# A change to a kernel

A Trainium2 kernel in raw Bass. Each change is traced through the code before it is run; then its result is given, and at the end why.

## The inputs

From the reference program:

~~~python
D_MODEL = 1024
BATCH = 1
SEQ = 256
DEPTH = 2
EPS = 1e-6
ROPE_THETA = 10000.0
D_FF = 2816
GDN_HEADS = 4
GDN_DK = 128
GDN_DV = 128
GDN_CONV = 4
GDN_CHUNK = 64
RET_HEADS = 4
RET_DK = 64
RET_DV = 128
RET_CHUNK = 64
DIL_HEADS = 4
DIL_DH = 128
DIL_PATTERNS = ((128, 1), (512, 4), (2048, 16))
DIFF_HEADS = 4
DIFF_DK = 64
DIFF_DV = 128
Q_BLOCK = 128
GDN_QK_W = GDN_HEADS * GDN_DK
GDN_V_W = GDN_HEADS * GDN_DV
GDN_CONV_W = 2 * GDN_QK_W + GDN_V_W
RET_QK_W = RET_HEADS * RET_DK
RET_V_W = RET_HEADS * RET_DV
IN0_SPLITS = (GDN_CONV_W, GDN_V_W, GDN_HEADS, GDN_HEADS, RET_QK_W, RET_QK_W, RET_V_W, RET_V_W)
IN0_W = sum(IN0_SPLITS)
MIX0_W = GDN_V_W + RET_V_W
DIL_W = DIL_HEADS * DIL_DH
DIFF_QK_W = DIFF_HEADS * 2 * DIFF_DK
DIFF_V_W = DIFF_HEADS * DIFF_DV
IN1_SPLITS = (DIL_W, DIL_W, DIL_W, DIFF_QK_W, DIFF_QK_W, DIFF_V_W)
IN1_W = sum(IN1_SPLITS)
MIX1_W = DIL_W + DIFF_V_W
MEM_LEN = 256
GROUP_WIDTH = D_MODEL // 2
D_MIX = 3 * GROUP_WIDTH
MOBA_HEAD_DIM = 64
def setup_inputs(seed=0):
    out = dict(first_inputs(seed))
    for name, value in second_inputs(seed + 1).items():
        if name != "x":
            out[name + "_2"] = value
    return out
def setup_inputs(seed=0):
    import zlib
    import numpy as np
    out = dict(_drawn_inputs(seed))
    spreads = {}
    factors = {'l0_ffn1_norm': 3.757,
     'l0_gdn_norm': 5.034,
     'l0_ffn2_norm': 6.21,
     'l1_ffn1_norm': 6.699,
     'l1_mix_norm': 3.939,
     'l1_lambda_q1': 5.287,
     'l1_lambda_k1': 7.792,
     'l1_lambda_q2': 4.146,
     'l1_lambda_k2': 7.163,
     'l1_diff_norm': 6.354,
     'l1_ffn2_norm': 8.0,
     'norm_g_2': 4.076,
     'moba_q_norm_2': 8.0,
     'moba_k_norm_2': 8.0,
     'hgrn_lb_logits_2': 3.26,
     'hgrn_o_norm_2': 6.318,
     'mem_norm_g_2': 8.0,
     'mem_q_norm_2': 8.0,
     'mem_k_norm_2': 8.0}
    for name, (base, spread) in spreads.items():
        noise = np.random.default_rng([zlib.crc32(name.encode()), seed]).standard_normal(out[name].shape)
        drawn = base * np.exp(spread * noise) if base else spread * noise
        out[name] = jnp.asarray(drawn.astype(out[name].dtype))
    for name, factor in factors.items():
        out[name] = (out[name] * factor).astype(out[name].dtype)
    return out
~~~

## The kernel

This version passes the check below. Parts that the changes do not touch are left out, as marked.

~~~python
import math
from contextlib import ExitStack
import numpy as np
import concourse.bass as bass
from concourse import mybir
F32 = mybir.dt.float32
F32R = mybir.dt.float32r
I32 = mybir.dt.int32
U32 = mybir.dt.uint32
ALU = mybir.AluOpType
ACT = mybir.ActivationFunctionType
AX = mybir.AxisListType.X
P = 128
SEQ = 256
TILES = SEQ // P
D = 1024
DC = D // P
# ... lines 18 to 22 left out
SLOTS = 3
# ... lines 24 to 29 left out
COUNTS = [("ffn0", 3 * UPS), ("in0", 14), ("out0", 4), ("ffn1", 3 * UPS), ("ffn2", 3 * UPS),
          ("in1", 12), ("out1", 4), ("ffn3", 3 * UPS), ("mem0", 4), ("in2_0", 20), ("out2_0", 6),
          ("mem1", 4), ("in2_1", 20), ("out2_1", 6)]
BASE = {}
PANELS = 0
for _name, _n in COUNTS:
    BASE[_name] = PANELS
    PANELS += _n
N_OF = dict(COUNTS)
# ... lines 39 to 53 left out
def tables():
# ... lines 55 to 59 left out
    def swap(n, half, signs=True, width=None):
# ... lines 61 to 66 left out
    def rope(dim):
# ... lines 68 to 82 left out
    cos64, sin64 = rope(64)
# ... lines 84 to 91 left out
    half = 8
# ... lines 93 to 118 left out
TABLE_W = max(t.shape[1] for t in TABLES[1:])
RESIDUALS = {"mix0": "ffn0", "ffn1": "out0", "ffn2": "ffn1", "mix1": "ffn2", "ffn3": "out1", "final": "ffn3",
# ... lines 121 to 127 stand in the diff
    return [[(engine, kind, (units[r - lag],)) for engine, kind, lag in steps if 0 <= r - lag < len(units)]
            for r in range(len(units) + max(lag for _, _, lag in steps))]
def lagged(steps, units):
    return sum(rounds(steps, units), [])
def merge(*chains):
    return [sum((c[i] for c in chains if i < len(c)), []) for i in range(max(map(len, chains)))]
def weave(chain, pieces, places):
    out, rest = [], []
    pieces = sorted(zip(places, range(len(pieces)), pieces))
# ... lines 137 to 157 left out
NORM_COLS = [("pe", "cn_sum", 1), ("act", "cn_sq", 0), ("act", "cn_rstd", 1), ("dve", "cn_use", 1)]
# ... lines 159 to 162 left out
ROPE = [("pe", "swap", 0), ("dve", "rope", 0)]
# ... lines 164 to 179 left out
    before = RESIDUALS.get(tag)
# ... lines 181 to 191 left out
    before = RESIDUALS.get(tag, "")
# ... lines 193 to 195 left out
def panel_steps(name, extra=None, start=0, stop=None):
    return sum(panel_list(name, extra, start, stop), [])
# ... lines 198 to 235 left out
def delta_rounds():
# ... lines 237 to 241 left out
    out += [both(("pe", "kk"), ("dve", "a_low")) + [("act", "silu", ("in0", 9)), ("act", "logs", ())],
# ... lines 243 to 245 left out
    doubling = [both(("pe", "turn_m"), ("act", "t_rows"), ("pool", "corner", 0))]
    for s in range(3):
# ... lines 248 to 263 stand in the diff
        out += [[], [("act", "f_ln2", (l,)), ("dve", "f_log2", (l,))]]
    out += [[("act", "k_gate", (l,)), ("dve", "cum_f", (l,))], [("pe", "diagonal", (l,)), ("dve", "diagonal_in", (l,))]]
# ... lines 266 to 295 left out
def late_splits(name):
    n = BASE[name] + N_OF[name]
    return splits(n + 1, n + 2)
# ... lines 299 to 309 left out
    return sum((columns(tag, b) for b in range(PAIRS)), [])
def scaled(tag):
    return sum(([("dve", "norm_x", (tag, b))] + columns(tag, b) for b in range(PAIRS)), [])
def order():
# ... lines 314 to 324 left out
    for p, (product, evacuate, *late) in enumerate(panel_list("in0", None, 0, 6)):
        out.append(("pe", "ab_mm", ()) if p == 1 else product)
        if p == 0:
            out += [("pe", "norm_sum", ("mix0",)), ("act", "rstd", ("mix0",))]
        his, los = [[x for x in late if x[0] == e] for e in ("act", "dve")]
        out += [evacuate] + his + [("act", "tap", (p,))]
        if p == 1:
            out += [("pe", "rstd_rows", ("mix0",)), ("dve", "rstd_cols", ("mix0",)), ("dve", "ab_scale", ()), ("act", "ab_exp", ()),
                    ("dve", "ab", ()), ("act", "softplus", ()), ("dve", "g", ())]
# ... lines 334 to 341 stand in the diff
    out += first[1:] + second[1:] + [("pe", "lam_sum", ()), ("pe", "rstd_rows", ("mix1",)), ("dve", "rstd_cols", ("mix1",))]
    out += others[0] + [("dve", "ropes_scaled", ()), ("act", "lam_exp", ()), ("dve", "lam", ())] + others[1]
    load, *stats = mem_norm(0)
    out += [s for s in stats if s[1] != "turn_x"]
    out += weave(rounds(ROPE, [("r64b", g) for g in (0, 2, 1, 3)]), panel_list("in1", None, 4, 8), range(4))
    ropes = [[(e, k, (("r128", g),)) for g in pair for e, k, _ in ROPE] for pair in ((0, 2), (1, 3))]
    heads = rounds(SCORES_FIRST, [("dif", h) for h in range(4)] + [("dil", h) for h in range(4)])
    pair = lambda *steps: [(e, k, (("fo", g),)) for e, k in steps for g in (0, 1)]
# ... lines 350 to 378 left out
            out += panel_steps("out2_1")
    for t in range(TILES):
        for half in range(2):
# ... lines 382 to 391 left out
def at(engine, kind, *args):
    return COUNT_AT[engine, kind, args]
def build(nc, x_in, mem_in, pos_in, panels, gains, small_in, tab0, tab1, tab2, tab3, out):
    with ExitStack() as ctx:
# ... lines 396 to 403 left out
        act_two = sb("act_two", [P, 12, 2, SEQ], F32R)
        act_hi, act_lo = act_two[:, :, 0], act_two[:, :, 1]
        g_two = sb("g_two", [P, 4, 2, SEQ], F32R)
        pair = sb("pair", [P, 2048])
# ... lines 408 to 412 left out
        table = sb("table", [P, TABLE_W])
# ... lines 414 to 418 left out
        ps = ctx.enter_context(nc.psum_tensor("ps", [P, 8, 512], F32))
# ... lines 420 to 426 left out
        def tab(s, name):
            a, n = PLACES[s][name]
            return table[:, a:a + n]
# ... lines 430 to 432 left out
        def region(a, *shape):
            n = int(np.prod(shape))
            v = work[:, a:a + n]
            if len(shape) == 2:
                return v.rearrange("p (a b) -> p a b", a=shape[0])
            if len(shape) == 3:
                return v.rearrange("p (a b c) -> p a b c", a=shape[0], b=shape[1])
            return v
        def grid(ap, a):
            return ap.rearrange("p (a b) -> p a b", a=a)
# ... lines 443 to 451 left out
        rqk = region(7216, 4, SEQ)
# ... lines 453 to 462 left out
        m_mat = region(14384, TILES, 4, P)
        v_beta = region(0, TILES, 4, P)
# ... lines 465 to 471 stand in the diff
        dv = region(3072, TILES, 512)
        dqk = region(7168, 8, SEQ)
# ... lines 474 to 498 left out
        half_mean, rstd, sumsq = stat[:, 0:2], stat[:, 2:4], stat[:, 98:102]
# ... lines 500 to 510 left out
        pe_done, act_done, dve_done, pool_done = (done[e] for e in ("pe", "act", "dve", "pool"))
        act_chain, dve_chain = sem("act_chain"), sem("dve_chain")
        panel_loaded = [sem(f"panel_loaded_{i}") for i in range(SLOTS)]
        panel_hi, panel_lo, panel_used = sem("panel_hi"), sem("panel_lo"), sem("panel_used")
# ... lines 515 to 517 left out
        first_hi, first_lo = sem("first_hi"), sem("first_lo")
# ... lines 519 to 522 left out
        loads = ["gains", "const"] + [a[0] for e, k, a in ORDER if k == "load"]
        loaded = {n: sem(f"loaded_{n}") for n in loads}
        stored = sem("stored")
        bank_ready = sem("bank_ready")
        def evac(name, k):
# ... lines 528 to 534 stand in the diff
            ropes["r64b", g] = (dqk[:, 2 * g:2 * g + 2], tab(2, "swap64"), tab(2, "cos64"), tab(2, "sin64"), 6 + g // 2,
                                evac("in1", g))
            for l in range(2):
                unit_ = ((f"mq{l}", f"mk{l}")[g // 2], g % 2)
                ropes[unit_] = (mo_qk[:, 2 * g:2 * g + 2], tab(3, "swapp"), cos_a, sin_a, 2 + g // 2, ("dve", "cn_use", unit_))
        rope_list = [a for e, k, a in ORDER if k == "swap"]
# ... lines 541 to 589 left out
        def score_bank(unit, m, back=False):
# ... lines 591 to 621 left out
                dest[f"in2_{l}", 6 + k] = (blocks(mo_qk, k), "cols", ACT.Copy)
        for k in range(6):
# ... lines 624 to 637 stand in the diff
        def blocks_again(k):
            return g_two[:, 0:4] if k == 2 else act_two[:, 8:12]
# ... lines 640 to 646 stand in the diff
            return gain_c[:, c, GAINS.index(tag):GAINS.index(tag) + 1]
        def slot_of(tag, c):
            return (FIRST_SLOT.get(tag, 0) + c) % 12
        def turned(tag, b):
            if tag == "mem0":
                return ps[:, b]
            return ps[:, (0 if tag == "ffn0" else 4) + b]
        def rows_of(tag):
            return mem0_rows if tag == "mem0" else xn_rows
        def column_of(tag, c):
            if tag == "ffn0" or tag.startswith("mem"):
                return turned(tag, c // 2)[:, SEQ * (c % 2):SEQ * (c % 2) + SEQ], ("pe", "turn_x", tag, c // 2)
# ... lines 659 to 677 left out
        def of(j, const, step):
            return const if j is None else j * step + const
        def steps(engine, handlers):
            for e, kind, args in ORDER:
                if e == engine:
                    handlers[kind](*args)
        def delta_bank(t, i):
            return (0, 1, 2, 6, 7, 3)[3 * t + i]
        def out_block(l, b):
            first = (FIRST_SLOT[f"pre{l}"] + (b if b < 4 else b - 4)) % 12
# ... lines 688 to 700 left out
        def _(sp):
# ... lines 702 to 709 left out
            def load_panel(n):
                if n >= SLOTS:
                    sp.wait_ge(panel_lo, n - SLOTS + 1)
                s, (kind, i, b) = n % SLOTS, part_of(n)
                if kind in ("early", "late"):
                    a = 0 if kind == "early" else D // 2
                    for m in range(2):
                        to = raw[:, s, 1024 * m:1024 * m + 1024].rearrange("p (c d) -> p c d", c=2)
                        low = panels[b + 6 * i + 3 * m + 4].rearrange("p (c d) -> p c d", c=2)
# ... lines 719 to 724 stand in the diff
        @block.gpsimd
        def _(pool):
            def load(tag):
                if tag == "tab1":
                    pool.wait_ge(panel_used, 2)
# ... lines 730 to 736 left out
            def corner(s, t):
                pool.wait_ge(dve_done, at("dve", "base16", t))
                pool.wait_ge(pe_done, at("pe", "double_y", s - 1, t) if s else at("pe", "pow4", t))
                nc.gpsimd.tensor_tensor(pw_n[:, t], a_low[:, t], spread(tab(1, ("e16", "e32", "e64")[s]), 4), ALU.mult).then_inc(pool_done, 1)
# ... lines 741 to 747 left out
            def add(tag, b):
                pool.wait_ge(act_done, at("act", "sq", tag, b))
                if b > 1:
                    pool.wait_ge(pool_done, at("pool", "add", tag, b - 1))
                nc.gpsimd.tensor_tensor(pair[:, 0:512], pair[:, 0:512], pair[:, 512 * b:512 * b + 512], ALU.add).then_inc(pool_done, 1)
            def store(t, half):
# ... lines 754 to 760 left out
        def _(pe):
# ... lines 762 to 777 left out
            def up(slot, bank, form, n, j=None, step=0, parts=(0, 1), slots=range(DC)):
                pe.wait_ge(panel_lo, of(j, n + 1, step))
# ... lines 780 to 782 left out
                if parts[-1] == 1:
                    ins.then_inc(panel_used, 1)
            def up_by_column(slot, bank, form, n, tag):
                pe.wait_ge(panel_lo, n + 1)
                if tag.startswith("mem"):
                    pe.wait_ge(dve_done, at("dve", "x_lo", tag, 7 if tag == "mem0" else 3))
# ... lines 789 to 792 left out
                ins.then_inc(panel_used, 1)
            def up_two(slot, bank, n, j=None, step=0, slots=range(DC), tag=None, columns=range(DC)):
                if n > 1:
                    pe.wait_ge(panel_lo, of(j, n + 1, step))
                for c in columns:
                    if n < 2 and c % 2 == 0:
                        pe.wait_ge(first_lo if c < DC - 2 else panel_lo, 3 * n + c // 2 + 1 if c < DC - 2 else n + 1)
                    if tag:
                        pe.wait_ge(dve_done, at("dve", "x_lo", tag, c))
                    w = [weight(slot, c, P * half, P, UPW) for half in (0, 1)]
                    for half in (0, 1):
                        pe.matmul(grid(ps[:, bank + half], 2), w[half][0], act_two[:, slots[c]], start=c == 0, stop=False)
                    for half in (0, 1):
# ... lines 806 to 821 stand in the diff
                    for half in range(2):
                        for c in range(2):
                            l = [a[:, c, P * t:P * t + P] for a in parts]
                            ins = three(ps[:, 2 * t + half], l, weight(slot, c, 512 * half, 512, D),
                                        first and c == 0, last and c == 1)
                        if last and (t, half) != (TILES - 1, 1):
                            ins.then_inc(bank_ready, 1)
                ins.then_inc(panel_used, 1)
            def gate_first(f, b):
# ... lines 831 to 835 left out
            def down_half(f, p, upper, g, quarters, first, last):
                n = BASE[f"ffn{f}"] + p
                for d in range(4):
                    bank = 4 * upper + d
# ... lines 840 to 851 left out
            def ffn(f):
                b, c = BASE[f"ffn{f}"], f * UPS
                for p in range(2, FFN_LOOP):
                    kind, i = FFN_PARTS[p]
                    if kind == "gate":
                        if gate_bank(f, i - 1) == 4:
                            pe.wait_ge(gate_added, c + i)
# ... lines 859 to 866 stand in the diff
                            pe.wait_ge(dve_done, at("dve", "keep_x", PAIRS - 1))
                        pe.wait_ge(panel_lo, b + p + 1)
                        pe.wait_ge(gate_ready, c + 2 * i + 2)
                        down_half(f, p, 0, [blocks_of(2 * i), blocks_of(2 * i + 1)], range(4), i == 0, False).then_inc(panel_used, 1)
            def up_first(f):
                n = BASE[f"ffn{f}"] + 1
                up_two(n % SLOTS, up_bank(f, 0), n, slots=[slot_of(f"ffn{f}", i) for i in range(DC)])
            def ffn_down(f, p):
                kind, i = FFN_PARTS[p]
                c = f * UPS
                pe.wait_ge(panel_lo, BASE[f"ffn{f}"] + p + 1)
                if kind == "both":
                    pe.wait_ge(gate_ready, c + UPS)
                    down_half(f, p, 0, [blocks_of(UPS - 1)], (0, 2), False, True)
                    down_half(f, p, 1, [blocks_of(UPS - 1)], (1, 3), False, False).then_inc(panel_used, 1)
                else:
                    g = [blocks_of(2 * i), blocks_of(2 * i + 1)]
                    if i in AGAIN.values():
# ... lines 885 to 907 stand in the diff
                    tag = {"in0": "mix0", "in1": "mix1", "in2_0": "pre0", "in2_1": "pre1"}.get(name, name)
                    if k >= 2:
                        e, *read = evac(name, k - 2)
                        pe.wait_ge(done[e], at(e, *read))
                    elif name.startswith("in2"):
                        pe.wait_ge(act_done, at("act", "evacuate", "mem" + name[-1], k + 2))
                    if k:
                        up(n % SLOTS, bank_of(name, k), dest[name, k][1], n, parts=parts, slots=[slot_of(tag, i) for i in range(DC)])
                    else:
# ... lines 917 to 922 stand in the diff
                n = len(GAINS)
                for c in range(DC):
                    ins = pe.transpose(ps[:, 7, n * c:n * c + n], gain_rows[:, P * c:P * c + P], ident[0:n, 0:n])
                ins.then_inc(pe_done, 1)
            def turn_x(tag, b):
# ... lines 928 to 931 left out
                if tag == "mem0":
                    pe.wait_ge(dve_done, at("dve", "residual", "ffn3", b // 2))
                if tag == "mem1":
                    pe.wait_ge(dve_done, at("dve", "gate_out", ("matt0", 1)))
# ... lines 936 to 940 left out
            def turn_back(b):
                if b < 2:
                    pe.wait_ge(act_done, at("act", "cn_rstd", ("sq1", b)))
# ... lines 944 to 950 left out
            def norm_sum(tag):
                pe.wait_ge(pool_done, at("pool", "add", tag, PAIRS - 1))
# ... lines 953 to 956 left out
                pe.matmul(o, cst("ones"), pair[:, SEQ:2 * SEQ], start=False, stop=True).then_inc(pe_done, 1)
            def rstd_rows(tag):
                pe.wait_ge(act_done, at("act", "rstd", tag))
# ... lines 960 to 962 left out
            def ab_mm():
                n = BASE["in0"] + 1
                pe.wait_ge(dve_done, at("dve", "residual", "ffn0", 3))
                pe.wait_ge(dve_done, at("dve", "wab_lo"))
                pe.wait_ge(panel_lo, n + 1)
# ... lines 968 to 972 left out
                used.then_inc(panel_used, 1)
# ... lines 974 to 993 left out
            def turn_k():
# ... lines 995 to 1027 left out
            def double_y(s, t):
# ... lines 1029 to 1032 left out
                else:
                    pe.wait_ge(dve_done, at("dve", "doubled", s - 1, t))
                heads(ps[:, delta_bank(t, 0)], lambda h: pw_n[:, t, h], lambda h: m_mat[:, t, h]).then_inc(pe_done, 1)
            def double(s, t):
# ... lines 1037 to 1041 left out
            def u(t):
                if t == 0:
                    pe.wait_ge(dve_done, at("dve", "doubled", 2, 1))
                else:
                    pe.wait_ge(dve_done, at("dve", "v_less"))
                heads(ps[:, t], lambda h: m_mat[:, t, h], lambda h: v_beta[:, t, h]).then_inc(pe_done, 1)
            def state_mm():
                pe.wait_ge(act_done, at("act", "v_new", 0))
                heads(ps[:, 0], lambda h: k_dec[:, h], lambda h: v_new[:, 0, h]).then_inc(pe_done, 1)
            def from_state():
                pe.wait_ge(act_done, at("act", "state_copy"))
                heads(ps[:, 1], lambda h: qk[:, 4 + h, tok(1)], lambda h: state[:, h]).then_inc(pe_done, 1)
            def delta_out(g):
                pe.wait_ge(act_done, at("act", "v_new", 1))
                pe.wait_ge(dve_done, at("dve", "q_decayed"))
# ... lines 1057 to 1062 left out
            def ret_scores(h):
                pe.wait_ge(dve_done, at("dve", "rope", ("r64", 1)))
                if h >= 2:
                    pe.wait_ge(dve_done, at("dve", "ret_decay", h - 2))
                r = slice(64 * (h % 2), 64 * (h % 2) + 64)
                q, k = rqk[r, h // 2], rqk[r, 2 + h // 2]
                pe.matmul(ps[:, 2 + h % 2, 0:SEQ], k[:, 0:P], q, start=True, stop=True)
                pe.matmul(ps[:, 2 + h % 2, SEQ:384], k[:, P:SEQ], q[:, P:SEQ], start=True, stop=True).then_inc(pe_done, 1)
            def weighted(o, v0, v1, first, second, full=False):
                pe.matmul(o, v0, first, start=True, stop=False, skip_group_check=True)
# ... lines 1073 to 1080 stand in the diff
                if rope_index[unit] >= 2:
                    pe.wait_ge(dve_done, at("dve", "rope", rope_list[rope_index[unit] - 2][0]))
                for t_ in ("tab1", "tab2", "tab3"):
                    if unit[0] in {"tab1": ("r64",), "tab2": ("r128", "r64b"), "tab3": ("mq0", "mk0", "mq1", "mk1")}[t_]:
# ... lines 1085 to 1090 stand in the diff
                pe.wait_ge(act_done, at("act", "cn_sq", unit))
                if unit[0] in ("mq0", "mq1") and unit[1] == 0:
                    pe.wait_ge(dve_done, at("dve", "level_in", int(unit[0][2]), 7))
                if unit[0] == "fo":
                    pe.wait_ge(dve_done, at("dve", "mask_max", ("dil", 3)))
                if unit[0][:2] == "sq":
                    pe.wait_ge(act_done, at("act", "evacuate", "in2_" + unit[0][2], 18 + unit[1]))
                pe.matmul(ps[:, bank], ones, sq[norm_index[unit] % 2], start=True, stop=True).then_inc(pe_done, 1)
            def scores(unit):
# ... lines 1100 to 1102 left out
                if unit[0].startswith("moba") and unit[1] < 2:
                    pe.wait_ge(act_done, at("act", "cn_rstd", ("ho" + unit[0][4], 1)))
# ... lines 1105 to 1107 left out
                for m, (q, k) in enumerate(maps):
                    bank = ps[:, score_bank(unit, m)]
# ... lines 1110 to 1113 left out
            def turn_p(unit):
# ... lines 1115 to 1118 left out
                p, bank = probs[:, i % 2, 0], ps[:, 2 + i % 2]
# ... lines 1120 to 1128 left out
            def attend(unit):
# ... lines 1130 to 1132 left out
                if unit in (("dil", 0), ("dil", 2)):
                    pe.wait_ge(act_done, at("act", "evacuate", "in1", 11))
                if unit[0].startswith("moba") and unit[1] == 0:
                    pe.wait_ge(dve_done, at("dve", "cn_use", ("ho" + unit[0][4:], 1)))
                    pe.wait_ge(act_done, at("act", "evacuate", "in2_" + unit[0][4:], 19))
                if unit[0].startswith("matt") and unit[1] == 0:
                    pe.wait_ge(dve_done, at("dve", "gate_out", ("moba" + unit[0][4:], 1)))
# ... lines 1140 to 1161 left out
            def hgrn_out(l, g):
                pe.wait_ge(dve_done, at("dve", "level_in", l, 7))
                for i in range(2):
                    h, o = 2 * g + i, ps[:, 6 + g, SEQ * i:SEQ * i + SEQ]
                    v0, v1 = ih[:, 0, P * h:P * h + P], ih[:, 1, P * h:P * h + P]
                    pe.matmul(o[:, 0:P], v0, h_s[:, 0, h], start=True, stop=True)
# ... lines 1168 to 1174 stand in the diff
                         "from_state": from_state, "delta_out": delta_out, "ret_scores": ret_scores, "ret_out": ret_out,
                         "swap": swap, "cn_sum": cn_sum, "scores": scores, "turn_p": turn_p, "attend": attend,
                         "lam_sum": lam_sum, "diagonal": diagonal, "level": level, "hgrn_out": hgrn_out})
        @block.scalar
        def _(act):
# ... lines 1180 to 1184 left out
            def split_hi(n, j=None, step_=0):
                s = n % SLOTS
                act.wait_ge(panel_loaded[s], 16 * loads_of(n))
                if n >= SLOTS:
                    act.wait_ge(panel_used, of(j, n - SLOTS + 1, step_))
                nc.scalar.activation(w_hi[:, s], raw[:, s], ACT.Copy).then_inc(panel_hi, 1)
            def half_hi(n, part):
                s, h = n % SLOTS, PANEL // 2
                if part == 0:
                    act.wait_ge(panel_loaded[s], 16 * loads_of(n))
                    act.wait_ge(panel_used, n - SLOTS + 1)
                c = slice(h * part, h * part + h)
                nc.scalar.activation(w_hi[:, s, c], raw[:, s, c], ACT.Copy).then_inc(panel_hi if part else upper_hi, 1)
            def first_hi_(n, b):
                c = slice(QUARTER * b, QUARTER * b + QUARTER)
                act.wait_ge(first_loaded[n][b], 16)
                nc.scalar.activation(w_hi[:, n, c], raw[:, n, c], ACT.Copy).then_inc(first_hi if b < PAIRS - 1 else panel_hi, 1)
            def ffn(f):
# ... lines 1203 to 1210 left out
            def again_hi(f, k):
                p = next(p for p, part in enumerate(FFN_PARTS) if AGAIN.get(part) == k)
                act.wait_ge(panel_used, BASE[f"ffn{f}"] + p + 1)
# ... lines 1214 to 1225 left out
            def row_rstd(tag, t):
                step(nc.scalar.activation(rstd[:, t:t + 1], sumsq[:, 2 * t + 1:2 * t + 2], ACT.Ln, bias=half_mean[:, t:t + 1],
                                          scale=1 / D))
                nc.scalar.activation(rstd[:, t:t + 1], rstd[:, t:t + 1], ACT.Exp, scale=-0.5).then_inc(act_done, 1)
# ... lines 1230 to 1257 left out
            def evacuate(name, k):
# ... lines 1259 to 1329 left out
            def state_copy():
                act.wait_ge(pe_done, at("pe", "state"))
                copy_back(state, 0)
            def cn_sq(unit):
# ... lines 1334 to 1339 left out
            def cn_rstd(unit):
                _, _, inv, _, _, _, _, bank, _ = norms[unit]
# ... lines 1342 to 1403 left out
        def _(dve):
# ... lines 1405 to 1412 left out
            def finish(ins):
                finished[0] += 1
                ins.then_inc(dve_done, 1)
                dve.wait_ge(dve_done, finished[0])
            finished = [0]
            def half_lo(n, part):
# ... lines 1419 to 1427 left out
            def first_lo_(n, b):
                c = slice(QUARTER * b, QUARTER * b + QUARTER)
                if b < PAIRS - 1:
                    dve.wait_ge(first_hi, (PAIRS - 1) * n + b + 1)
                else:
                    dve.wait_ge(panel_hi, n + 1)
                tt(w_lo[:, n, c], raw[:, n, c], w_hi[:, n, c].bitcast(F32), ALU.subtract).then_inc(first_lo if b < PAIRS - 1 else panel_lo, 1)
            def split_lo(n, j=None, step_=0):
                s = n % SLOTS
                dve.wait_ge(panel_hi, of(j, n + 1, step_))
                tt(w_lo[:, s], raw[:, s], w_hi[:, s].bitcast(F32), ALU.subtract).then_inc(panel_lo, 1)
            def ffn(f):
                b, c = BASE[f"ffn{f}"], f * UPS
                for p in range(FFN_LOOP):
                    kind, i = FFN_PARTS[p]
                    if kind == "gate":
                        a = gate_bank(f, i)
                        dve.wait_ge(panel_used, b + p + 1)
                        nc.vector.tensor_reduce(grid(gate_x, 2), ps[:, a:a + 2].rearrange("p b (k n) -> p b n k", k=2), AX, ALU.add).then_inc(gate_added, 1)
                        if i == 0:
                            dve.wait_ge(act_done, at("act", "rstd", f"ffn{f}"))
# ... lines 1449 to 1453 left out
                    elif kind == "up":
                        a = up_bank(f, i)
                        dve.wait_ge(panel_used, b + p + 1)
                        nc.vector.tensor_reduce(grid(up_x, 2), ps[:, a:a + 2].rearrange("p b (k n) -> p b n k", k=2), AX, ALU.add).then_inc(up_added, 1)
# ... lines 1458 to 1477 left out
            def gain_cols():
                dve.wait_ge(pe_done, at("pe", "turn_gains"))
                finish(nc.vector.tensor_copy(gain_c[:], grid(ps[:, 7, 0:DC * len(GAINS)], DC)))
            def keep_x(b):
                dve.wait_ge(act_done, at("act", "sq", "ffn0", b))
                finish(nc.vector.tensor_copy(x[:, 2 * b:2 * b + 2], grid(ps[:, b], 2)))
            def residual(name, b):
                if b < PAIRS - 1:
                    dve.wait_ge(bank_ready, 3 * DOWNS.index(name) + b + 1)
                else:
                    dve.wait_ge(panel_used, BASE[name] + N_OF[name])
                c = slice(2 * b, 2 * b + 2)
                if name.startswith("ffn"):
# ... lines 1491 to 1497 stand in the diff
                else:
                    dve.wait_ge(panel_used, BASE["out2_1"] + N_OF["out2_1"])
                c = slice(512 * half, 512 * half + 512)
                finish(tt(x_rows[:, t, c], ps[:, 2 * t + half], x_rows[:, t, c], ALU.add))
            def scale(tag, t):
                dve.wait_ge(act_done, at("act", "row_rstd", "mem0", t))
                dve.wait_ge(loaded[tag], 16)
                finish(ts(rows_of(tag)[:, t], rows_of(tag)[:, t], rstd[:, t:t + 1], None, ALU.mult))
            def final_x(c):
                dve.wait_ge(act_done, at("act", "rstd", "final"))
                finish(stt(x[:, c], x[:, c], gain_col("final", c), r_b[:], ALU.mult, ALU.mult))
            def norm_x(tag, b):
                dve.wait_ge(act_done, at("act", "rstd", tag))
# ... lines 1511 to 1514 left out
            def ropes_scaled():
                dve.wait_ge(loaded["tab2"], 16)
# ... lines 1517 to 1520 left out
            def x_lo(tag, c):
                src, _ = column_of(tag, c)
                dve.wait_ge(act_done, at("act", "x_hi", tag, c | 1 if tag == "ffn0" or tag.startswith("mem") else c))
                s = slot_of(tag, c)
                finish(stt(act_lo[:, s], src, gain_col(tag, c), act_hi[:, s].bitcast(F32), ALU.mult, ALU.subtract))
            def evacuate(name, k):
                to, _, _ = dest[name, k]
                dve.wait_ge(panel_used, BASE[name] + k + 1)
                dve.wait_ge(act_done, at("act", "rstd", "mix0"))
# ... lines 1530 to 1567 left out
            def q_decayed():
# ... lines 1569 to 1572 left out
            def k_decayed():
                dve.wait_ge(pe_done, at("pe", "turn_k"))
# ... lines 1575 to 1602 left out
            def doubled(s, t):
                dve.wait_ge(pe_done, at("pe", "double", s, t))
# ... lines 1605 to 1607 left out
            def v_less():
                dve.wait_ge(pe_done, at("pe", "from_state"))
                tmp = grid(xn[:, 0:512], 4)
                step(tt(tmp, grid(ps[:, 1], 4), along(bge[:, 0:4], P), ALU.mult))
                finish(tt(v_beta[:, 1], v_beta[:, 1], tmp, ALU.subtract))
# ... lines 1613 to 1619 stand in the diff
                if unit[0][0] == "m":
                    dve.wait_ge(act_done, at("act", "sines"))
                tmp = grid(xn[:, 512:1024], 2)
                step(tt(tmp, grid(ps[:, bank], 2), spread(sin, 2), ALU.mult))
# ... lines 1624 to 1628 left out
            def cn_use(unit):
                src, _, _, k, to, gate, b, _, _ = norms[unit]
                dve.wait_ge(act_done, at("act", "cn_rstd", unit))
# ... lines 1632 to 1639 left out
            def gate_out(unit):
                gate, bank, last = gates[unit]
                dve.wait_ge(pe_done, at("pe", "attend", last))
# ... lines 1643 to 1784 left out
def kernel(**inputs):
# ... lines 1786 to 1790 left out
    def down(w, order=None):
        return [w[2 * P * r:2 * P * (r + 1)].reshape(2, P, D).transpose(1, 0, 2).reshape(P, PANEL)
                for r in order or range(w.shape[0] // (2 * P))]
    def ffn(name):
# ... lines 1795 to 1842 left out
~~~

## The check

Each version is built for the chip and then run in the instruction-level simulator with its race detector on. The run must end, and the outputs must be finite and agree with the reference within bounds. A version can fail by a data race, a semaphore race, a deadlock, NaN or inf, wrong values, a read of memory that it has not written, or a refusal by the build. The simulator fills memory that was never written with NaN and refuses most reads of bytes that still belong to an earlier tile.

## Change 1, to the kernel above

~~~diff
--- before.py
+++ after.py
@@ -121,7 +121,7 @@
              "pre1": "out2_0", "end": "out2_1"}
 DOWNS = list(RESIDUALS.values())
 LATE = {name: (BASE[name] + N_OF[name] + SLOTS - 1, min(BASE[name] + N_OF[name] + SLOTS, PANELS)) for name in DOWNS}
-UNCOUNTED = {"half", "half_hi", "half_lo", "gate_first", "up_first", "first_hi", "first_lo", "ffn_down", "logs", "split_hi", "split_lo", "ffn", "panel", "load", "store"}
+UNCOUNTED = {"out_part", "half", "half_hi", "half_lo", "gate_first", "up_first", "first_hi", "first_lo", "ffn_down", "logs", "split_hi", "split_lo", "ffn", "panel", "load", "store"}
 PAIRS = DC // 2
 FIRST_SLOT = {"mem0": 0, "pre0": 8, "mem1": 4, "pre1": 0}
 def rounds(steps, units):
@@ -248,16 +248,25 @@
         doubling += [both(("pe", "double_y", s), ("act", "y", s)),
                      both(("pe", "double", s), ("dve", "doubled", s), *([("pool", "corner", s + 1)] if s < 2 else []))]
     beside = [[("pe", "turn_v", (0,)), ("pe", "turn_v", (1,)), ("dve", "v_beta", (0,)), ("dve", "v_beta", (1,))],
-              [("dve", "q_decayed", ()), ("pe", "turn_k", ()), ("dve", "k_decayed", ())]]
-    return out + merge(doubling, beside)
-def delta_end():
-    return [[("pe", "u", (0,)), ("act", "v_new", (0,))], [("pe", "state", ()), ("act", "state_copy", ())],
-            [("pe", "from_state", ()), ("dve", "v_less", ())], [("pe", "u", (1,)), ("act", "v_new", (1,))],
-            [("pe", "delta_out", (0,))]] + merge([[("pe", "delta_out", (1,))]], rounds(NORM_COLS, [("do", 0), ("do", 1)]))
-def retention_rounds():
-    return (rounds(ROPE, [("r64", 0), ("r64", 1)])
-            + rounds([("pe", "ret_out", 1), ("pe", "ret_scores", 0), ("dve", "ret_decay", 0)], [0, 1, 2, 3])
-            + rounds(NORM_COLS, [("ro", 0), ("ro", 1)]))
+              [("pe", "turn_k", ()), ("dve", "k_decayed", ()), ("pe", "swap", (("r64", 0),)), ("dve", "rope", (("r64", 0),))],
+              [("pe", "swap", (("r64", 1),)), ("dve", "q_decayed", ()), ("dve", "rope", (("r64", 1),))],
+              [(e, k, (h,)) for h in (0, 1) for e, k in (("pe", "ret_scores"), ("dve", "ret_decay"))],
+              [(e, k, (h,)) for h in (2, 3) for e, k in (("pe", "ret_scores"), ("dve", "ret_decay"))]]
+    return out + merge(doubling[:-2], beside)
+def delta_tail():
+    o = BASE["out0"]
+    pe = [("double_y", 2, 0), ("double_y", 2, 1), ("double", 2, 0), ("double", 2, 1), ("ret_out", 0), ("ret_out", 1), ("u", 0),
+          ("cn_sum", ("ro", 0)), ("state",), ("ret_out", 2), ("from_state",), ("ret_out", 3), ("u", 1), ("cn_sum", ("ro", 1)),
+          ("delta_out", 0), ("delta_out", 1), ("out_part", "out0", 0, 0, 2), ("cn_sum", ("do", 0)), ("out_part", "out0", 0, 2, 4),
+          ("cn_sum", ("do", 1)), ("out_part", "out0", 0, 4, 8), ("panel", "out0", 1), ("panel", "out0", 2), ("panel", "out0", 3)]
+    act = [("y", 2, 0), ("y", 2, 1), ("evacuate", "in0", 13), ("half_hi", o + 1, 0), ("half_hi", o + 1, 1), ("cn_sq", ("ro", 0)), ("v_new", 0),
+           ("cn_rstd", ("ro", 0)), ("state_copy",), ("half_hi", o + 2, 0), ("cn_sq", ("ro", 1)), ("v_new", 1), ("cn_rstd", ("ro", 1)),
+           ("half_hi", o + 2, 1), ("cn_sq", ("do", 0)), ("cn_sq", ("do", 1)), ("cn_rstd", ("do", 0)), ("cn_rstd", ("do", 1)),
+           ("split_hi", o + 3), ("split_hi", o + 4), ("split_hi", o + 5)]
+    dve = [("doubled", 2, 0), ("doubled", 2, 1), ("half_lo", o + 1, 0), ("half_lo", o + 1, 1), ("v_less",), ("cn_use", ("ro", 0)),
+           ("cn_use", ("ro", 1)), ("half_lo", o + 2, 0), ("half_lo", o + 2, 1), ("cn_use", ("do", 0)), ("cn_use", ("do", 1)),
+           ("split_lo", o + 3), ("split_lo", o + 4)]
+    return [(e, k, tuple(a)) for e, steps in (("pe", pe), ("act", act), ("dve", dve)) for k, *a in steps]
 def hgrn_rounds(l):
     out = [[("dve", "f_abs", (l,)), ("act", "f_ln", (l,))], [("dve", "f_log", (l,))]]
     if l:
@@ -334,8 +343,8 @@
         out += [("dve", "conv", (p - 1,))][:p] + ([("act", "conv_silu", (p - 2,))] if p > 1 else []) + los
     conv_end = [[], [], [("dve", "conv", (5,)), ("act", "conv_silu", (4,)), ("act", "conv_silu", (5,)), ("act", "logs", ())]]
     out += weave(conv_end + delta_rounds()[1:], halves(panel_list("in0", None, 6)), BESIDE_0)
-    out += sum(merge(delta_end(), retention_rounds()), []) + late_splits("in0")
-    out += [("pool", "load", ("tab2",)), ("pool", "load", ("mem0",))] + panel_steps("out0")
+    out.remove(("act", "evacuate", ("in0", 13)))
+    out += delta_tail() + [("pool", "load", ("tab2",)), ("pool", "load", ("mem0",))]
     out += ffn_steps(1) + ffn_tail(1, "ffn2") + ffn_steps(2) + ffn_tail(2, "mix1") + norm_steps("mix1") + [("dve", "lam_mul", ())]
     first, second, *others = panel_list("in1", None, 0, 4)
     out += first[:1] + [("pe", "half", ("in1", 1, 0)), ("pe", "norm_sum", ("mix1",)), ("act", "rstd", ("mix1",)), ("pe", "half", ("in1", 1, 1))]
@@ -465,7 +474,7 @@
         v_new = region(1024, TILES, 4, P)
         state = region(2048, 4, P)
         k_dec = region(2560, 4, P)
-        ret_p = region(12336, 4, 384)
+        ret_p = [region(5168, 384), region(5552, 384), pair[:, 512:896], pair[:, 1536:1920]]
         g_kept = region(12336, 6, 512)
         cqk = region(0, 8, SEQ)
         cv = region(2048, TILES, 512)
@@ -528,7 +537,7 @@
             return ("dve" if (name, k) in EVACUATED_BY_DVE else "act", "evacuate", name, k)
         ropes = {}
         for g in range(2):
-            ropes["r64", g] = (rqk[:, 2 * g:2 * g + 2], tab(1, "swap64"), tab(1, "cos64"), tab(1, "sin64"), 2 + g, evac("in0", 13))
+            ropes["r64", g] = (rqk[:, 2 * g:2 * g + 2], tab(1, "swap64"), tab(1, "cos64"), tab(1, "sin64"), 3 - g, evac("in0", 11))
         for g in range(4):
             ropes["r128", g] = (cqk[:, 2 * g:2 * g + 2], tab(2, "swap128"), tab(2, "cos128"), tab(2, "sin128"), 6 + g // 2,
                                 evac("in1", 4 + g))
@@ -624,14 +633,14 @@
             for l in range(2):
                 dest[f"in2_{l}", 10 + k] = (blocks(z2, k), "cols", ACT.Copy)
         def sum_bank(tag):
-            return 0 if tag.startswith("ffn") and tag != "ffn2" else 7
+            return 0 if tag in ("ffn0", "ffn3") else 7
         def part_of(n):
             name = next(m for m, k in COUNTS if BASE[m] <= n < BASE[m] + k)
             return (*FFN_PARTS[n - BASE[name]], BASE[name]) if name.startswith("ffn") else (None, 0, BASE[name])
         def loads_of(n):
             return sum(2 if part_of(m)[0] in ("early", "late") else 1 for m in range(n % SLOTS, n + 1, SLOTS))
         def gate_bank(f, i):
-            return 0 if (f, i) == (2, 0) else 4
+            return 0 if f in (1, 2) and i == 0 else 4
         def blocks_of(i):
             a = 8 + 2 * i if i < 2 else 4
             return act_two[:, a:a + 2] if i in (0, 1, UPS - 1) else g_two[:, 2 * (i % 2):2 * (i % 2) + 2]
@@ -640,7 +649,7 @@
         def g_of(i):
             return g_kept[:, i - 2] if 2 <= i < 8 else pair[:, 1024:1536]
         def up_bank(f, i):
-            return 2 if (f, i) == (2, 0) else 6
+            return 2 if f in (1, 2) and i == 0 else 6
         def rb(n):
             return spread(r_b[:], n)
         def gain_col(tag, c):
@@ -719,6 +728,8 @@
                         sp.dma_start(to, low[:, :, a:a + D // 2]).then_inc(panel_loaded[s], 16)
                 else:
                     source = {"gate": b + 3 * i - 1 if i else b, "up": b + 3 * i if i else b + 1, "both": b + 3 * UPS - 1, None: n}[kind]
+                    if b == BASE["out0"]:
+                        source = b + (n - b + 2) % 4
                     sp.dma_start(raw[:, s], panels[source]).then_inc(panel_loaded[s], 16)
             for n in range(2, PANELS):
                 load_panel(n)
@@ -806,16 +817,17 @@
                         ins = pe.matmul(ps[:, bank + half, 0:SEQ], w[half][1], act_hi[:, slots[c]], start=False, stop=c == DC - 1)
                 if columns[-1] == DC - 1:
                     ins.then_inc(panel_used, 1)
-            def down(slot, parts, first, last, n, j=None, step=0):
-                pe.wait_ge(panel_lo, of(j, n + 1, step))
-                for d in range(DC):
+            def down(slot, parts, first, last, n, bank=0, pieces=range(DC)):
+                pe.wait_ge(panel_lo, n + 1)
+                for d in pieces:
                     for c in range(2):
-                        o = ps[:, d // 2, SEQ * (d % 2):SEQ * (d % 2) + SEQ]
+                        o = ps[:, bank + d // 2, SEQ * (d % 2):SEQ * (d % 2) + SEQ]
                         ins = three(o, weight(slot, c, P * d, P, D), [a[:, c, :] for a in parts],
                                     first and c == 0 and d % 2 == 0, last and c == 1, True)
                     if last and d % 2 and d < DC - 1:
                         ins.then_inc(bank_ready, 1)
-                ins.then_inc(panel_used, 1)
+                if pieces[-1] == DC - 1:
+                    ins.then_inc(panel_used, 1)
             def down_rows(slot, parts, first, last, n):
                 pe.wait_ge(panel_lo, n + 1)
                 for t in range(TILES):
@@ -859,8 +871,8 @@
                         gate_or_up(f, i, 4, p)
                     elif kind == "up":
                         pe.wait_ge(up_added, c + i)
-                        if (f, i) == (2, 1):
-                            pe.wait_ge(act_done, at("act", "rstd", "ffn2"))
+                        if f in (1, 2) and i == 1:
+                            pe.wait_ge(act_done, at("act", "rstd", f"ffn{f}"))
                         gate_or_up(f, i, 6, p)
                     else:
                         if (f, i) == (0, 0):
@@ -885,23 +897,24 @@
                         pe.wait_ge(dve_done, at("dve", "again_lo", f, i))
                         g = [blocks_again(i)[:, 0:2], blocks_again(i)[:, 2:4]]
                     down_half(f, p, 1, g, range(4), i == 0, p == len(FFN_PARTS) - 1).then_inc(panel_used, 1)
-            def panel(name, k, parts=(0, 1)):
+            def panel(name, k, parts=(0, 1), pieces=range(DC)):
                 n = BASE[name] + k
                 if name.startswith("out"):
-                    last = {("out0", 0): ("cn_use", ("do", 1)), ("out0", 2): ("cn_use", ("ro", 1)), ("out1", 0): ("cn_use", ("fo", 1)), ("out1", 2): ("gate_out", ("dil", 1))}
+                    last = {("out0", 0): ("cn_use", ("ro", 1)), ("out0", 2): ("cn_use", ("do", 1)), ("out1", 0): ("cn_use", ("fo", 1)), ("out1", 2): ("gate_out", ("dil", 1))}
                     for l in range(2):
                         last.update({(f"out2_{l}", 0): ("cn_use", (f"ho{l}", 1)), (f"out2_{l}", 2): ("y_lo", l, 2),
                                      (f"out2_{l}", 4): ("y_lo", l, 10)})
                     if (name, k) in last:
                         pe.wait_ge(dve_done, at("dve", *last[name, k]))
-                    if (name, k) == ("out0", 0):
-                        pe.wait_ge(act_done, at("act", "cn_rstd", ("ro", 1)))
                     if name in ("out0", "out1"):
-                        b = {"out0": 2 * k, "out1": 2 * k + 4}[name]
+                        b = {"out0": (2 * k + 4) % 8, "out1": 2 * k + 4}[name]
                     else:
                         b = ((2 * k + 8) % 12 + FIRST_SLOT["pre" + name[-1]]) % 12
                     parts = (act_hi[:, b:b + 2], act_lo[:, b:b + 2])
-                    (down_rows if name == "out2_1" else down)(n % SLOTS, parts, k == 0, k == N_OF[name] - 1, n)
+                    if name == "out2_1":
+                        down_rows(n % SLOTS, parts, k == 0, k == N_OF[name] - 1, n)
+                    else:
+                        down(n % SLOTS, parts, k == 0, k == N_OF[name] - 1, n, 2 if name == "out0" else 0, pieces)
                 else:
                     if (name, k) in (("in0", 0), ("in0", 1), ("in1", 0), ("in1", 1), ("mem0", 0), ("mem0", 1)):
                         pe.wait_ge(dve_done, at("dve", "residual", {"in0": "ffn0", "in1": "ffn2", "mem0": "ffn3"}[name], 2))
@@ -917,6 +930,8 @@
                         up_by_column(n % SLOTS, bank_of(name, k), dest[name, k][1], n, tag)
             def half_panel(name, k, half):
                 panel(name, k, (half,))
+            def out_part(name, k, a, b):
+                panel(name, k, pieces=range(a, b))
             def turn_gains():
                 pe.wait_ge(loaded["const"], 16)
                 pe.wait_ge(loaded["gains"], 16)
@@ -1073,8 +1088,9 @@
                 return pe.matmul(o if full else o[:, P:SEQ], v1, second, start=False, stop=True, skip_group_check=True)
             def ret_out(h):
                 pe.wait_ge(dve_done, at("dve", "ret_decay", h))
+                pe.wait_ge(act_done, at("act", "evacuate", "in0", 13))
                 weighted(ps[:, 4 + h // 2, SEQ * (h % 2):SEQ * (h % 2) + SEQ], rv[:, 0, P * h:P * h + P], rv[:, 1, P * h:P * h + P],
-                         ret_p[:, h, 0:SEQ], ret_p[:, h, SEQ:384]).then_inc(pe_done, 1)
+                         ret_p[h][:, 0:SEQ], ret_p[h][:, SEQ:384]).then_inc(pe_done, 1)
             def swap(unit):
                 values, matrix, _, _, bank, ready = ropes[unit]
                 pe.wait_ge(done[ready[0]], at(*ready))
@@ -1085,6 +1101,8 @@
                         pe.wait_ge(loaded[t_], 16)
                 if unit[0] == "r64b":
                     pe.wait_ge(dve_done, at("dve", "ropes_scaled"))
+                if unit[0] == "r64":
+                    pe.wait_ge(dve_done, at("dve", "k_decayed") if unit[1] else at("dve", "v_beta", 1))
                 pe.matmul(ps[:, bank], matrix, values, start=True, stop=True).then_inc(pe_done, 1)
             def cn_sum(unit):
                 src, ones, _, _, _, _, _, bank, _ = norms[unit]
@@ -1168,7 +1186,7 @@
                     pe.matmul(o[:, P:SEQ], v0, h_s01[:, h], start=True, stop=False)
                     ins = pe.matmul(o[:, P:SEQ], v1, h_s[:, 1, h], start=False, stop=True)
                 ins.then_inc(pe_done, 1)
-            steps("pe", {"ffn": ffn, "up_first": up_first, "ffn_down": ffn_down, "panel": panel, "half": half_panel, "gate_first": gate_first, "turn_gains": turn_gains, "turn_x": turn_x,
+            steps("pe", {"ffn": ffn, "up_first": up_first, "ffn_down": ffn_down, "panel": panel, "half": half_panel, "out_part": out_part, "gate_first": gate_first, "turn_gains": turn_gains, "turn_x": turn_x,
                          "turn_back": turn_back, "norm_sum": norm_sum, "rstd_rows": rstd_rows, "ab_mm": ab_mm, "cumsum": cumsum, "turn_v": turn_v,
                          "turn_k": turn_k, "kk": kk, "turn_a": turn_a, "pow2": pow2, "pow4": pow4, "pow8": pow8, "pow16": pow16,
                          "turn_m": turn_m, "kq": kq, "double_y": double_y, "double": double, "u": u, "state": state_mm,
@@ -1491,7 +1509,7 @@
                     step(stt(x[:, c], ps[:, c, 0:SEQ], 0.5, x[:, c], ALU.mult, ALU.add))
                     finish(stt(x[:, c], ps[:, c, SEQ:2 * SEQ], 0.5, x[:, c], ALU.mult, ALU.add))
                 else:
-                    finish(tt(x[:, c], grid(ps[:, b], 2), x[:, c], ALU.add))
+                    finish(tt(x[:, c], grid(ps[:, (2 if name == "out0" else 0) + b], 2), x[:, c], ALU.add))
             def last_rows(t, half):
                 if (t, half) != (TILES - 1, 1):
                     dve.wait_ge(bank_ready, 3 * DOWNS.index("out2_1") + 2 * t + half + 1)
@@ -1613,7 +1631,7 @@
             def ret_decay(h):
                 dve.wait_ge(pe_done, at("pe", "ret_scores", h))
                 a, _ = PLACES[1]["ret"]
-                finish(tt(ret_p[:, h], ps[:, 2 + h % 2, 0:384], table[:, a + 384 * h:a + 384 * h + 384], ALU.mult))
+                finish(tt(ret_p[h], ps[:, 2 + h % 2, 0:384], table[:, a + 384 * h:a + 384 * h + 384], ALU.mult))
             def rope(unit):
                 values, _, cos, sin, bank, _ = ropes[unit]
                 dve.wait_ge(pe_done, at("pe", "swap", unit))
~~~

### Trace

1. Hunks in order.
 - `UNCOUNTED` gains `out_part`.
 - `delta_rounds` moves the ropes and retention scores beside the doubling and drops its last two rounds. `delta_tail` replaces `delta_end` and `retention_rounds` with one list per engine.
 - `order` removes `late_splits("in0")` and `panel_steps("out0")`, and moves evacuate 13.
 - `ret_p` moves from work 12336 to work 5168 and 5552 and `pair[512:896]`, `pair[1536:1920]`.
 - r64 swap banks become 3 and 2, ready at evacuate 11.
 - `sum_bank("ffn1")` becomes 7; ffn1's first gate and up banks become 0 and 2.
 - `load_panel` rotates the out0 sources.
 - `down` takes a bank and pieces; `panel` changes blocks and waits.
 - `ret_out` waits for evacuate 13, and the r64 swap gets a wait. `residual` and `ret_decay` follow the new places.

2. Round counts. `doubling` has 1 + 3*2 = 7 rounds, and `[:-2]` leaves 5. The last kept round is s=1's double, which includes `("pool", "corner", s + 1)` for s=2. The dropped double_y, y, double and doubled of s=2 all reappear in `delta_tail` with args (2, t). None is lost or repeated.

3. Can swap r64,0 overwrite live data in bank 3? It waits for `v_beta` 1, and r64,1 (bank 2) waits for `k_decayed`. `ret_scores` waits for rope r64,1; DVE runs rope 0 before rope 1, and `finish` waits for each, so banks 3 and 2 have been read. `ret_scores` 2 and 3 wait for `ret_decay` 0 and 1. The turn_v and turn_k banks are left out; the two waits fit banks 2 and 3.

4. Is evacuate 11 enough for the rope? Panels 12 and 13 come later, and rv is covered by `ret_out`'s new wait at evacuate 13. The layout of `dest` and the places `BESIDE_0` are left out. The wait names whichever engine `evac` gives, so only a wrong placement could block it, and no printed line shows one.

5. `ret_p` storage. Work 5168..5936 lies below `rqk` at 7216 and above `k_dec`, which ends at 3072. The tenant of 5168 is in left-out lines. `ret_decay` follows `ret_scores` on PE, after turn_v and turn_k, so operands of those transposes are finished. For `pair`, the mix0 adds and norm_sum come before; PE completes matmuls in program order, as the Trainium skill's tensor engine page states, so the `ret_scores` wait covers norm_sum's reads. The squares of ffn1 follow the residuals of out0, after every `ret_out`. The place of `sq` is left out.

6. First half of the tail. PE: double_y 2,t waits for corner and doubled 1; double waits for y; `ret_out` 0 waits for evacuate 13, which on ACT follows y 2,1, already fed by PE. `u` 0 waits for doubled 2,1. ACT then does half_hi o+1 (needs panel_used o-1, from panel 12), cn_sq ro 0 (after ret_out 1), v_new 0 (after `u` 0) and cn_rstd ro 0 (after cn_sum ro 0). The order of PE matches; no cycle.

7. Second half. state needs v_new 0; from_state needs state_copy, which on ACT precedes half_hi o+2 and cn_sq ro 1. v_less feeds `u` 1, and v_new 1 feeds delta_out. DVE's cn_use ro 0 and ro 1 need rstd steps whose cn_sum precede out_part on PE. out_part needs panel_lo o+1. Panel 1 needs o+2 (half_lo o+1), panel 2 needs o+3 (half_lo o+2), and panel 3 needs panel_lo o+4 from split_lo o+3, which needs panel_used o+1 from panel 0. That closes too.

8. Does cn_sum ro 0 meet unread scores? Even if its bank is 2, `u` 0 before it waits for doubled 2,1, and DVE issued ret_decay 3 earlier with counted finishes. So banks 2 and 3 were read. Were the ro sums in 0 or 1 they would meet `u`; `norms` is left out. The removed wait on cn_rstd ro 1 is implied by cn_use ro 1, which waits on that rstd.

9. `down` for out0 uses banks 2..5. Pieces (0,2) write bank 2, (2,4) bank 3 and (4,8) banks 4 and 5. The ro outputs in 4 and 5 were read by cn_sq and by cn_use ro 1, both covered. cn_sum do runs between the pieces; formerly it ran beside scores in 3 and ret_out in 4 and 5, which fits its sums lying elsewhere. The zero region is one bank, per the Trainium skill's PSUM page, so a start in another bank leaves the group open and whole. `first and c == 0 and d % 2 == 0` starts each bank once. panel_used rises only with `pieces[-1] == DC - 1`; bank_ready still rises three times, in panel 3.

10. Product order. k=0 loads source (0+2)%4 = 2 and uses block (0+4)%8 = 4; k=1: 3 and 6; k=2: 0 and 0; k=3: 1 and 2. Each matches its old pair. The cn_use waits are swapped alike: ro for k=0, do for k=2. `residual` reads 2+b, the bank written.

11. ffn1 banks. Gate 0 goes to 0,1, whose delta users end by cn_use do 1. up 0 goes to 2,3, read by residuals 0 and 1, ahead of the later x_lo. Gate 1 in 4,5 has no gate_added wait because gate_bank(1,0) is 0, and residuals 2 and 3 precede the x_lo of columns 4..7. The sum in bank 7 meets up 1 in 6,7, and the new condition waits for rstd ffn1 first. This mirrors ffn2.

12. Splits. Is each panel split once? ACT lists o+1..o+5 but DVE lists only up to split_lo o+4. If nobody issues split_lo o+5, `panel_lo` ends one short and PE hangs. `LATE["out0"]` begins at o+6. Lines 181 to 195, where `before = RESIDUALS.get(tag, "")` treats the residual stages, are left out and may issue that lo step after a residual. The printed lines do not decide it; the asymmetry remains the main doubt. Likewise the upper_hi count in `half_lo` is left out.

13. Weighing. Every printed wait closes and no certain fault appears. The ranked doubts are a missing split_lo o+5 (hang), then an unseen tenant of work 5168 or `pair`. The riskiest new access is out_part into banks 4 and 5 over the retention outputs, closed by `("out0", 0): ("cn_use", ("ro", 1))`. The forecast is a pass.

Verdict before the run: it passes the check (chance of passing: 70 in 100).

### Result

The version failed with a data race.

~~~text
RaceCondition: Single-core race (core 0)
WRITE(act_two) without proper synchronization with prior op READ(act_two) which is PE instruction #2231, but this WRITE is only synchronized with PE instructions through #2210.
Prior Instruction I-3188 :  PE Matmult out=[dt.float32@ps_set+2816:[[4096, 128], [1, 256]]] in=[dt.float32r@act_two_set+1024:[[6144, 128], [1, 256]], dt.float32r@w_lo_set+4992:[[6144, 128], [1, 128]]] start_tensor_calc=False stop_tensor_calc=False tile_size=(128, 128) tile_position=(0, 0) 
Current Instruction I-11630 : ACT Activation wait:S[dve_done]>=99 out=[dt.float32r@act_two_set+1024:[[6144, 128], [1, 256]]] in=[dt.float32@x_set+512:[[2048, 128], [1, 256]], 0, dt.float32@gain_c_set+24:[[88, 128], [1, 1]], 0] func=ActivationFunctionType.Copy  update:S[act_done]++1
~~~

## Trying a fix

The read is PE's: `ps` offset 2816 is the second half of bank 5, so `out0` with d = 7, and `act_two` offset 1024 is the hi part of slot 2, which only panel k = 3 takes, since (2*3+4)%8 = 2. The write is ACT's: `x` offset 512 is column 2, into the same slot of `act_hi`, likely `x_hi` of ffn1. `residual("out0", 1)` frees columns 2 and 3 at panel 3's second `bank_ready`, raised after d = 3, while d = 4 to 7 still read slots 2 and 3. The old last block, 6, met columns 6 and 7, freed by `panel_used`. The rotated `b` set it off. Columns 2 and 3 must wait for the whole last panel. Waiting in `residual` keeps the rotation and covers hi and lo writes. `out1` ends on slots 10 and 11, clear of this slip.

~~~diff
--- before.py
+++ after.py
@@ -1501,5 +1501,5 @@
                 finish(nc.vector.tensor_copy(x[:, 2 * b:2 * b + 2], grid(ps[:, b], 2)))
             def residual(name, b):
-                if b < PAIRS - 1:
+                if b < PAIRS - 1 and (name, b) != ("out0", 1):
                     dve.wait_ge(bank_ready, 3 * DOWNS.index(name) + b + 1)
                 else:
~~~

Residual 1 of `out0` now waits for `panel_used` at the end of panel 3, after every read of slots 2 and 3; columns 0 and 1 use slots last read in panel 2. The `bank_ready` counts stay as they are, and panel 3 needs only `split_lo(o + 3)`, which DVE has already issued, so no cycle forms. The remaining risk is a later fault in ffn1's new banks that this race hid; their order mirrors ffn2, so a pass is likely. Chance of passing: 82 in 100.

The patched version passed the check.

The run shows that with this wait the race is gone and that the check finds no fault behind it; no chip ran it. The patch cures the fault. It gives up the overlap of residual 1 with panel 3's d = 4 to 7 and, if residual 2 follows it on DVE (the order is in left-out lines), that of residual 2 with d = 6 and 7. "Columns 2 and 3 must wait for the whole last panel" is stricter than the fault asks: only the writes to slots 2 and 3 of `act_two` need that wait, not the residual into `x`. It also holds only for an order that ends on those slots: taking blocks 4, 0, 2, 6, sources and `cn_use` waits alike, would end on slots 6 and 7 (not run).

## Why change 1 failed

A slot may be overwritten only once its last reader has finished, and a count raised midway through a panel orders only the matmuls up to it. The rule comes from the message and the Trainium skill's architecture page: engines run in parallel, and unsynchronised access is a real hazard. Before the change, panel order and column order agreed, so an early release never met a slot still being read. A chip could overwrite the operand; no chip run shows it (not run).

The trace in hindsight. Step 10 went wrong by omission. It computed "k=3: 1 and 2" and checked that weights and blocks pair correctly, that the `cn_use` waits are swapped with them and that `residual` reads the bank written. It did not ask who next writes slots 2 and 3. `slot_of("ffn1", 2)` in the failing version is 2, and the printed `residual` and `down` show the early release; only the wait that ties the likely `x_hi` to the residual is inferred.

Step 11 came near it: it followed the residuals and `x_lo` for banks in PSUM, but not the SBUF slots that ffn1's columns overwrite. Step 13's choice of banks 4 and 5 as the riskiest access was therefore misplaced, and its forecast of a pass was wrong.

Step 12's doubt over `split_lo` o+5 was no fault: the patched version keeps the same lists and ended its run.

To carry over. When a change reorders the blocks that an accumulation reads, check for each slot which panel reads it last, and whether the next writer's wait covers that panel's final piece rather than only an early bank release.
